# A change to a kernel

A Trainium2 kernel in Tile. Each change is traced through the code before it is run; then its result is given, and at the end why.

## The inputs

From the reference program:

~~~python
D_MODEL = 1024
BATCH = 1
SEQ = 1024
DEPTH = 2
GRID_W = 64
CHUNK = 128
Q_BLOCK = 128
D_A = D_MODEL // 2
H_A = 8
HD_A = D_A // H_A
D_B = D_MODEL // 2
HEAD_DIM = 64
H_B = D_B // HEAD_DIM
KV_HEADS = 2
Q_PER_KV = H_B // KV_HEADS
D_KV = KV_HEADS * HEAD_DIM
ROPE_AXIS_DIM = HEAD_DIM // 2
ROPE_THETA = 10000.0
EPS = 1e-6
SPLITS = (D_A, D_A, D_A, D_B, D_KV, D_KV, D_B)
D_IN = sum(SPLITS)
D_MIX = D_A + D_B
DEPTH_2 = 1
N_MIXERS = 4
NORM_EPS = 1e-6
GLA_HEADS = 4
GLA_DK = D_MODEL // 2
GLA_DV = D_MODEL
GLA_RANK = 16
GLA_TAU = 16.0
GLA_CHUNK = 64
GLA_IN = 2 * GLA_DK + 2 * GLA_DV + GLA_RANK
RWKV_HEAD = 64
RWKV_HEADS = D_MODEL // RWKV_HEAD
RWKV_DECAY_RANK = 64
RWKV_A_RANK = 64
RWKV_GATE_RANK = 128
RWKV_GN_EPS = 64e-5
RWKV_SHIFT_MIXES = 6
SB_HEADS = 16
SB_HEAD_DIM = D_MODEL // SB_HEADS
SB_BLOCK = 128
ML_HEADS = 4
ML_DK = D_MODEL // 2
ML_DV = D_MODEL
ML_CHUNK = 64
ML_IN = 2 * ML_DK + 2 * ML_DV + 2 * ML_HEADS
FFN_DIM = 2816
CONV_WIDTH = 3
def setup_inputs(seed=0):
    out = dict(first_inputs(seed))
    for name, value in second_inputs(seed + 1).items():
        if name != "x":
            out[name + "_2"] = value
    return out
def setup_inputs(seed=0):
    import zlib
    import numpy as np
    out = dict(_drawn_inputs(seed))
    spreads = {}
    factors = {'ln_a_b': 2.915,
     'q_norm_g': 8.0,
     'k_norm_g': 8.0,
     'l0_norm1_2': 3.939,
     'l0_gla_b_alpha_2': 3.648,
     'l0_gla_out_norm_2': 8.0,
     'l0_norm2_2': 6.1,
     'l0_ffn_conv_b_2': 6.28,
     'final_norm_2': 2.891}
    for name, (base, spread) in spreads.items():
        noise = np.random.default_rng([zlib.crc32(name.encode()), seed]).standard_normal(out[name].shape)
        drawn = base * np.exp(spread * noise) if base else spread * noise
        out[name] = jnp.asarray(drawn.astype(out[name].dtype))
    for name, factor in factors.items():
        out[name] = (out[name] * factor).astype(out[name].dtype)
    return out
~~~

## The kernel

This version passes the check below. Parts that the changes do not touch are left out, as marked.

~~~python
from contextlib import ExitStack
import numpy as np
import concourse.bass as bass
import concourse.tile as tile
from concourse import mybir
F32 = mybir.dt.float32
F32R = mybir.dt.float32r
U32 = mybir.dt.uint32
AF = mybir.ActivationFunctionType
ALU = mybir.AluOpType
AX = mybir.AxisListType
PSUM = bass.MemoryType.PSUM
DRAM = bass.MemoryType.DRAM
EPS = 1e-6
NT = 8
KT = 8
FT = 22
N_WARM = 20
ALPHA, SB = 4, 1
FG, DEC = 2, 0
HP = 10
GU, PU, YU, LAG = 2, 1, 7, 3
HO = 50
TB, TM = 16, 2
NU = (1, 2, 3)
TG = ["tr", "tr", "o", "tr", "tr", "o"]
MAP = {0: (0, 1), 2: (0,), 4: (1,), 6: (0,), 8: (1,)}
MIDS = (4,)
OWN = (90,)
W5 = (87, 88, 91, 92, 93)
def build(tc, a):
    nc = tc.nc
    seq = [0]
    def T(pool, shape, tag, dt=F32, bufs=None):
        seq[0] += 1
        return pool.tile(shape, dt, tag=tag, name=f"{tag}_{seq[0]}", bufs=bufs)
    def opened(stack, name, side="left"):
        return stack.enter_context(tc.tile_pool(name=name, bufs=1, side=side, reuse_waits="tile"))
    def opened_psum(stack, name):
        return stack.enter_context(tc.tile_pool(name=name, bufs=1, space=PSUM, reuse_waits="tile"))
    def tt(out, in0, in1, op, eng=None):
        (eng or nc.vector).tensor_tensor(out=out, in0=in0, in1=in1, op=op)
    def stt(out, in0, scalar, in1, op0, op1):
        nc.vector.scalar_tensor_tensor(out=out, in0=in0, scalar=scalar, in1=in1, op0=op0, op1=op1)
    def mm(out, lhsT, rhs, start, stop):
        nc.tensor.matmul(out, lhsT, rhs, start=start, stop=stop)
    def act(out, in_, func, **kw):
        nc.scalar.activation(out=out, in_=in_, func=func, **kw)
    def load(out, in_):
        nc.sync.dma_start(out=out, in_=in_)
    def split(hi, lo, src, on_act=False):
        if on_act:
            nc.scalar.copy(hi, src)
        else:
            nc.vector.tensor_copy(hi, src)
        tt(lo, src, hi, ALU.subtract)
    top = ExitStack()
    top.enter_context(tc.manual_schedule(engines={mybir.EngineType.PE}))
    cst = opened(top, "cst")
    dram = top.enter_context(tc.tile_pool(name="dram", bufs=1, space=DRAM))
    ident = T(cst, [128, 128], "ident")
    load(ident, a["cst"][:, 0:128])
    identr = T(cst, [128, 128], "identr", F32R)
    nc.vector.tensor_copy(identr, ident)
    nhalf = T(cst, [128, 8], "nhalf")
    nc.vector.memset(nhalf, -0.5)
    def rstd_of(ss, n=1):
        v = T(cst, [128, n], f"ve{n}", bufs=4)
        nc.vector.tensor_scalar(out=v, in0=ss, scalar1=EPS, scalar2=None, op0=ALU.add)
        r = T(cst, [128, n], f"rs{n}", bufs=4)
        tt(r, v, nhalf[:, 0:n], ALU.pow, nc.gpsimd)
        return r
    def bcast(p, src, n, tag, bufs=1):
        t = T(p, [128, n], tag, bufs=bufs)
        load(t, src.broadcast_to([128, n]))
        return t
    xpool = opened(top, "xpool")
    def big(i, dt=F32R):
        return T(xpool, [128, 8192], f"X{i}", dt)
    def hT_half(i):
        return big(i).rearrange("p (s k t) -> p s k t", s=2, k=KT)
    class Weights:
        def __init__(self, names, p, p5, n5):
            self.p, self.p5, self.n5 = p, p5, n5
            self.chunks = [a[m][i] for m in names for i in range(a[m].shape[0])]
            self.done = []
            self.at = 0
        def get(self, n=1, ahead=4, on_act=False):
            i, self.at = self.at, self.at + n
            self.fill(ahead, on_act)
            return self.done[i:i + n]
        def fill(self, ahead, on_act=False):
            while len(self.done) < min(self.at + ahead, len(self.chunks)):
                i = len(self.done)
                if i in OWN:
                    raw = T(self.own, [128, 1024], "raw2")
                else:
                    raw = T(self.p, [128, 1024], "raw", bufs=2)
                load(raw, self.chunks[i])
                if i < 62 and (i - 62) % 8 > 2 or i in W5:
                    w = T(self.p5, [128, 2, 1024], "w5", F32R, bufs=5)
                else:
                    w = T(self.p, [128, 2, 1024], "w", F32R, bufs=3)
                split(w[:, 0], w[:, 1], raw, on_act)
                self.done.append(w)
    def to_T(src, dst, c0, ps_pool, n, k0=0, tag="tr"):
        for j in range(0, n, 4):
            ps = T(ps_pool, [128, 4, 128], tag, bufs=2 if tag == "tr" else 1)
            for k in range(4):
                nc.tensor.transpose(ps[:, k], src[:, (j + k) * 128:(j + k + 1) * 128], ident)
            split(dst[:, 0, k0 + j:k0 + j + 4, c0:c0 + 128],
                  dst[:, 1, k0 + j:k0 + j + 4, c0:c0 + 128], ps, on_act=True)
    def norm_scale(xt, xn, g, junk=None):
        ss = T(cst, [128, 1], "ss", bufs=4)
        act(xn if junk is None else junk, xt, AF.Square, scale=1.0 / 32, accum_out=ss)
        r = rstd_of(ss)
        stt(xn, xt, r, g, ALU.mult, ALU.mult)
    def steps3(ps, L, R, ks, first, last):
        for k in ks:
            mm(ps, L(k, 0), R(k, 0), k == first, False)
            mm(ps, L(k, 0), R(k, 1), False, False)
            mm(ps, L(k, 1), R(k, 0), False, k == last)
    def mm3(ps, L, R, n):
        steps3(ps, L, R, range(n), 0, n - 1)
    def stat(hT, t):
        h, c = hT[t // 4], (t % 4) * 128
        return lambda k, s: h[:, s, k, c:c + 128]
    def wcols(ws, ncol):
        per = 1024 // ncol
        v = [w.rearrange("p s (k c) -> p s k c", c=ncol) for w in ws]
        return lambda k, s: v[k // per][:, s, k % per, :]
    def tok(src, t):
        return src[t * 128:(t + 1) * 128, :]
    class Norms:
        def __init__(self, src, g, tile=None, ps_pool=None, ahead=2):
            self.src, self.g, self.tile, self.ps, self.ahead = src, g, tile, ps_pool, ahead
            self.raw, self.ready, self.at, self.hT = [], [], 0, []
        def fetch(self, xt=None):
            xt = self.tile("xt") if xt is None else xt
            load(xt, tok(self.src, len(self.raw)))
            self.raw.append(xt)
        def start(self, xn=None, junk=None):
            t = len(self.ready)
            if t < NT:
                if t == len(self.raw):
                    self.fetch()
                xn = self.tile("xn") if xn is None else xn
                norm_scale(self.raw[t], xn, self.g, junk)
                self.ready.append(xn)
        def turn(self, j, tag="tr"):
            if self.at % 4 == 0 and j == 0:
                self.hT.append(hT_half(self.at // 4))
            t = self.at
            to_T(self.ready[t][:, 512 * j:], self.hT[t // 4], (t % 4) * 128, self.ps, 4, 4 * j, tag)
            self.at += j
        def next(self):
            if self.at == NT:
                return
            while len(self.ready) < min(NT, self.at + self.ahead):
                self.start()
            self.turn(0)
            self.turn(1)
            self.start()
    x_cur = a["x"]
    sW = ExitStack()
    pW = opened(top, "pW")
    W = Weights(["w_in0", "w_out0", "w_in1", "w_out1", "gla_w_in", "gla_w_out", "w_up", "w_down"],
                pW, opened(sW, "pW5"), 94)
    g_pre = T(cst, [128, 1024], "gpre")
    norms = Norms(x_cur, g_pre)
    for l in range(2):
        sP = ExitStack()
        psL = opened_psum(sP, f"psA{l}")
        def tr(dt=F32):
            return T(psL, [128, 4, 128], "tr", dt, bufs=2)
        x_new = T(dram, [1024, 1024], f"x{l}")
        q_d = T(dram, [1024, 512], f"q{l}")
        y_d = T(dram, [1024, 512], f"y{l}")
        gb_d = T(dram, [512, 1024], f"gb{l}")
        sE = ExitStack()
        pE = opened(sE, f"pE{l}", "right")
        vn = [T(pE, [128, NT, 512], f"vn{s}", F32R) for s in range(2)]
        sN = ExitStack()
        pN = opened(sN, f"pN{l}", "right")
        norms.tile, norms.ps = lambda tag: T(pN, [128, 1024], tag, bufs=2), psL
        if l == 0:
            norms.fetch()
            load(g_pre, a["pre_g"][0:1, :].broadcast_to([128, 1024]))
            warm = tr()
            for _ in range(N_WARM):
                mm(warm[:, 0], ident, ident, True, True)
            norms.start()
            ws = W.get(4, 0, True)
            norms.start()
            norms.next()
        else:
            norms.start()
            norms.start()
            ws = W.get(4)
        hT = norms.hT
        lng = bcast(pE, a["ln_a_g"][l:l + 1, :], 512, "lng")
        lnb = bcast(pE, a["ln_a_b"][l:l + 1, :], 512, "lnb")
        sb = T(pE, [128, 8], "sb")
        load(sb, a["sb"][l])
        def token_block(ws, ncol, use, after=None, mid=None):
            for t in range(NT):
                ps = T(psL, [128, 512], "mm", bufs=6)[:, 0:ncol]
                for ks in (range(0, 4), range(4, KT)):
                    steps3(ps, stat(hT, t), wcols(ws, ncol), ks, 0, KT - 1)
                    if mid is not None and ks[0] == 0:
                        mid(t)
                use(t, ps)
                if after is not None:
                    after(t)
        def use_v(t, ps):
            st = T(pE, [128, 6], "bn", bufs=2)
            nc.vector.bn_stats(out=st, in_=ps)
            mv = T(pE, [128, 2], "mv", bufs=2)
            nc.vector.bn_aggr(out=mv, in_=st)
            r = rstd_of(mv[:, 1:2])
            v1 = T(pE, [128, 512], "t1", bufs=4)
            stt(v1, ps, mv[:, 0:1], lng, ALU.subtract, ALU.mult)
            stt(v1, v1, r, lnb, ALU.mult, ALU.add)
            split(vn[0][:, t], vn[1][:, t], v1, on_act=True)
# ... lines 225 to 230 left out
        def spatial(h):
            ps = T(psL, [128, 512], "mm", bufs=6)
            mm3(ps, lambda k, s: wsT[:, s, h * 128:h * 128 + 128],
                lambda k, s: vn[s][:, :, h * 64:h * 64 + 64], 1)
            act(yA[:, :, h * 64:h * 64 + 64], ps.rearrange("p (c d) -> p c d", d=64),
                AF.Identity, bias=sb[:, h:h + 1])
        late = []
        def use_g(t, ps):
            th = T(pE, [128, 512], "t1", bufs=4)
            act(th, ps, AF.Tanh, scale=0.5)
            stt(th, th, 1.0, ps, ALU.add, ALU.mult)
            late.append((t, th))
            if t >= 2:
                while late:
                    i, x = late.pop(0)
                    stt(yA[:, i], x, 0.5, yA[:, i], ALU.mult, ALU.mult)
        def after_g(t):
            if t == 1:
                for h in range(8):
                    spatial(h)
        token_block(W.get(4), 512, use_g, after_g)
        def use_u(t, ps):
            tt(yA[:, t], ps, yA[:, t], ALU.mult)
            load(tok(y_d, t), yA[:, t])
# ... lines 255 to 260 left out
        V = T(pR, [128, NT, 2, 192], "V", F32R)
# ... lines 262 to 299 left out
        def turn_k(t):
            kd = kds.pop(t)
            pk = tr(F32R)[:, 0:2]
            for s in range(2):
                nc.tensor.transpose(pk[:, s], kd[:, s], identr)
            for v in range(2):
                for e in range(2):
                    nc.scalar.copy(Kst[64 * e:64 * e + 64, :, v, t * 128:t * 128 + 128], pk[64 * v:64 * v + 64])
        token_block(W.get(2), 256, use_kv, lambda t: turn_k(t - 3) if t >= 3 else None)
        qTs, qss = {}, {}
        def use_q(t, ps):
            qr = T(pT, [128, 512], "t1", bufs=2)
            rope(qr, T(pT, [128, 512], "sq", bufs=2), T(pT, [128, 512], "qn", bufs=2), ps, 8, 0, t)
            if t == 0:
                qss[0] = T(pT, [128, 8, 2, 64], "qs", F32R)
                split_q(0, qr)
            else:
                load(tok(q_d, t), qr)
        def split_q(qt, q):
            split(qss[qt][:, :, 0], qss[qt][:, :, 1], q.rearrange("p (h d) -> p h d", d=64))
        def prep_turn(g):
            qt, kv = divmod(g, 2)
            qT = qTs[g] = T(pR, [128, 4, 128], "qT", F32R, bufs=2)
            pq = tr(F32R)
            for k in range(4):
                nc.tensor.transpose(pq[:, k], qss[qt][:, 4 * kv + k].rearrange("p s d -> p (s d)"), identr)
            nc.scalar.copy(qT, pq)
        token_block(W.get(4), 512, use_q, lambda t: kds and turn_k(min(kds)))
        ws = W.get(4)
        def gate_b(u, ps, th):
            hf, j = 1 - u // 4, u % 4
            for k in range(0, KT, 2):
                steps3(ps, wcols(ws[j:j + 1], 128), lambda k, s: hT[hf][:, s, k, :], range(k, k + 2), 0, KT - 1)
                if k < KT - 2:
                    yield
            act(th, ps, AF.Tanh, scale=0.5)
            stt(th, th, 1.0, ps, ALU.add, ALU.mult)
            load(gb_d[j * 128:(j + 1) * 128, hf * 512:hf * 512 + 512], th)
            yield
        for u in range(6):
            for _ in gate_b(u, T(psL, [128, 512], "mm", bufs=6), T(pT, [128, 512], "t1", bufs=2)):
                pass
            if u in (1, 2):
                prep_turn(u - 1)
        sT_.close()
        sP.close()
        sB = ExitStack()
        psL = opened_psum(sB, f"psB{l}")
        pB = opened(sB, f"pB{l}", "right")
        pQ = opened(sB, f"pQ{l}", "right")
        g_post = bcast(cst, a["post_g"][l:l + 1, :], 1024, "gpost")
        g_pre = bcast(cst, a["pre_g"][1:2, :] if l == 0 else a["norm1"], 1024, "gpre")
        XB = big(1, F32).rearrange("p (u k) -> p u k", u=8)
        qf, ya = XB[:, 7, 0:512], XB[:, 7, 512:1024]
        count = [0, 0]
        Ps, gbs, pos, yTs = {}, {}, {}, {}
        def prep_load(qt):
            gbs[qt] = T(pB, [128, 4, 128], "gb", bufs=2)
            for j in (0, 2):
                load(gbs[qt][:, j:j + 2], gb_d[128 * j:128 * j + 256, qt * 128:qt * 128 + 128]
                     .rearrange("(j p) t -> p j t", p=128))
            if qt:
                load(qf, tok(q_d, qt))
                qss[qt] = T(pQ, [128, 8, 2, 64], "qs", F32R)
                split_q(qt, qf)
        def scores(g):
            qt, kv = divmod(g, 2)
            sm = T(pQ, [128, 4], "sm", bufs=3)
            P = {}
            for hh in (0, 2, 1, 3):
                ps = T(psL, [128, 1024], "S", bufs=2)
                for c in range(2):
                    for s in range(2):
                        mm(ps[:, 512 * c:512 * c + 512], qTs[g][:, hh],
                           Kst[:, s, kv, 512 * c:512 * c + 512], s == 0, s == 1)
                    if c == 0:
                        yield
                nm = T(pQ, [128, 1], "nm", bufs=4)
                nc.vector.reduce_max(out=nm, in_=ps, axis=AX.X, negate=True)
                P[hh] = XB[:, count[1] % 7]
                count[1] += 1
                act(P[hh], ps, AF.Exp, bias=nm, accum_out=sm[:, hh:hh + 1])
                if hh == 3:
                    ri = T(pQ, [128, 4], "ri", bufs=3)
                    nc.vector.reciprocal(ri, sm)
                    rb = T(pQ, [128, 4, 64], "rb")
                    nc.vector.tensor_copy(rb, ri.unsqueeze(2).broadcast_to([128, 4, 64]))
                    Ps[g] = P, rb
                yield
        def turn(g, u):
            qt, kv = divmod(g, 2)
            P, rb = Ps[g]
            pr, k2 = divmod(u, 4)
            third = 8 * g + u < TB and (8 * g + u) % TM == TM - 1
            ptr = T(psL, [128, 4, 128], "o" if third else "tr", bufs=1 if third else 2)
            ptr = ptr.rearrange("p (k e) t -> p k e t", k=2)
            for k in range(2):
                for e in range(2):
                    kt = 2 * k2 + k
                    nc.tensor.transpose(ptr[:, k, e], P[pr + 2 * e][:, kt * 128:kt * 128 + 128], ident)
            PT = XA[:, count[0] % 8]
            count[0] += 1
            split(PT[:, 0], PT[:, 1], ptr, on_act=True)
            return PT
        def gate(g):
            qt, kv = divmod(g, 2)
            rb = Ps[g][1]
            pr_ = tr()[:, 0:2]
            for j in range(2):
                nc.tensor.transpose(pr_[:, j], rb[:, 2 * j:2 * j + 2].rearrange("p h d -> p (h d)"), ident)
            gr = gbs[qt][:, 2 * kv:2 * kv + 2]
            stt(gr, gr, 0.5, pr_, ALU.mult, ALU.mult)
        def attend(g, u, PT):
            qt, kv = divmod(g, 2)
            pr, k2 = divmod(u, 4)
            if k2 == 0:
                pos[pr] = T(psL, [128, 512], "po", bufs=1)[:, 0:256]
            po = pos[pr]
            for k in range(2):
                kt = 2 * k2 + k
                for s in range(2):
                    mm(po, V[:, kt, kv, pr * 64:pr * 64 + 128], PT[:, s, k].rearrange("p h t -> p (h t)"),
                       kt == 0 and s == 0, kt == 7 and s == 1)
            if k2 == 3:
                mine, other = slice(64 * pr, 64 * pr + 64), slice(64 - 64 * pr, 128 - 64 * pr)
                ol = T(pB, [128, 256], "ol")
                with tc.high_priority(HO):
                    nc.scalar.copy(ol[mine], po[other])
                    tt(ol[mine], po[mine], ol[mine], ALU.add)
                gr = gbs[qt][mine, 2 * kv:2 * kv + 2]
                tt(gr, ol[mine].rearrange("p (j t) -> p j t", j=2), gr, ALU.mult)
                if kv == 1 and pr == 1:
                    yb = yTs[qt, 1] = T(pB, [128, 2, 4, 128], "yb", F32R)
                    split(yb[:, 0], yb[:, 1], gbs.pop(qt), on_act=True)
        def turn_ya(qt):
            load(ya, tok(y_d, qt))
            yTs[qt, 0] = T(pB, [128, 2, 4, 128], "ya", F32R)
            to_T(ya, yTs[qt, 0], 0, psL, 4)
        def project(qt):
            xt = T(pB, [128, 1024], "xt")
            load(xt, tok(x_cur, qt))
            tmp = T(pB, [128, 1024], "tmp")
            ss = T(cst, [128, 2], "ss2", bufs=2)
            for c in range(2):
                ps = T(psL, [128, 512], "o", bufs=1) if qt < NT - 2 + (c == 0) else T(psL, [128, 1024], "S", bufs=2)[:, 0:512]
                for k in range(KT):
                    steps3(ps, lambda k, s: yTs[qt, k // 4][:, s, k % 4, :], wcols(wo[4 * c:4 * c + 4], 512),
                           [k], 0, KT - 1)
                    if k < KT - 1:
                        yield
                sl = slice(512 * c, 512 * c + 512)
                act(tmp[:, sl], ps, AF.Square, scale=1.0 / 32, accum_out=ss[:, c:c + 1])
                tt(tmp[:, sl], ps, g_post[:, sl], ALU.mult)
                if c == 1:
                    s = T(cst, [128, 1], "ss", bufs=4)
                    tt(s, ss[:, 0:1], ss[:, 1:2], ALU.add)
                    r = rstd_of(s)
                    stt(xt, tmp, r, xt, ALU.mult, ALU.add)
                    load(tok(x_new, qt), xt)
                yield
        wo = W.get(8, 0)
        units = [gate_b(6, T(psL, [128, 512], "o", bufs=1), T(pB, [128, 1024], "xt")[:, 0:512]),
                 gate_b(7, T(psL, [128, 512], "po", bufs=1), T(pB, [128, 1024], "tmp")[:, 0:512])]
        for i, _ in enumerate(scores(0)):
            next(units[i // 4])
        XA = big(0).rearrange("p (u s k h t) -> p u s k h t", u=8, s=2, k=2, h=2)
        prep_load(0)
        norms = Norms(x_new, g_pre, ps_pool=psL)
        lag, queue, stepped = [], [], [None]
        def step(*ks):
            if queue and stepped[0] != (g, u) and queue[0][1] % 8 in ks:
                next(queue[0][0])
                stepped[0] = g, u
                queue[0][1] += 1
                if queue[0][1] == 16:
                    queue.pop(0)
        for g in range(2 * NT):
            qt, kv = divmod(g, 2)
            nxt = scores(g + 1) if g + 1 < 2 * NT else iter(())
            if kv == 0 and qt + 1 < NT:
# ... lines 480 to 482 left out
            for u in range(8):
                if kv == 0 and u == 2 and qt > 0:
                    queue.append([project(qt - 1), 0])
                PT = turn(g, u)
                next(nxt, None)
                if u == GU:
                    gate(g)
                if u == PU and g + 2 < 2 * NT:
                    prep_turn(g + 2)
                step(1, 2, 3, 4, 5, 6, 7)
                if kv == 1 and u == YU:
                    turn_ya(qt)
                lag.append((g, u, PT))
                if len(lag) > LAG:
                    attend(*lag.pop(0))
                step(0)
                if g == 2 * NT - 1 and u in NU:
                    i = NU.index(u) + 1
                    norms.fetch(XB[:, i])
                    norms.start(XB[:, i], XB[:, 3 if i < 3 else 4])
        queue.append([project(NT - 1), 0])
        while lag:
            attend(*lag.pop(0))
        tags = iter(TG)
        for p, n in queue:
            for i in range(n, 16):
                if p is queue[-1][0]:
                    for j in MAP.get(i, ()):
                        norms.turn(j, next(tags))
                next(p)
        sB.close()
# ... lines 514 to 519 left out
    W.own = pY
# ... lines 521 to 534 left out
    was = T(pG, [128, 8, 128], "kk", F32R)
    def f4(dt=F32):
        return T(pG4, [128, NT, 128], "f4", dt, bufs=5)
    def pair():
        return T(W.p5, [128, 2, 1024], "w5", F32R, bufs=5)
    def f3(ps, L, R, start=True, stop=True):
        mm(ps, L[0], R[0], start, False)
        mm(ps, L[0], R[1], False, False)
        mm(ps, L[1], R[0], False, stop)
    norms.tile, norms.ps = lambda tag: f4().rearrange("p t i -> p (t i)"), psG
    norms.start()
    norms.start()
    on = bcast(cst, a["gla_out_norm"], 1024, "gpost")
    def gmm(n=512, tag="mm"):
        return T(psG, [128, 512], tag, bufs=2)[:, 0:n]
    def split_alpha():
        wal = f4()
        load(wal, a["w_alpha_down"])
        nc.vector.tensor_copy(was, wal)
        w4, r4 = (x.rearrange("p k (b u i) -> p k b u i", u=2, i=16) for x in (was, wal))
        tt(w4[:, :, :, 1], r4[:, :, :, 1], w4[:, :, :, 0], ALU.subtract)
        wu = f4().rearrange("p t i -> p (t i)")[:, 0:512]
        load(wu, a["w_alpha_up"])
        nc.vector.tensor_copy(wup, wu)
        nc.vector.tensor_scalar(out=wu, in0=wu, scalar1=cols[:, 0:1], scalar2=None, op0=ALU.mult)
        stt(wup, wup, cols[:, 1:2], wu, ALU.mult, ALU.add)
    def alpha_low():
        for hf in range(2):
            ps = gmm()
            for k in range(KT):
                for s in range(2):
                    mm(ps, was[:, k], hT[hf][:, s, k, :], k == 0 and s == 0, k == KT - 1 and s == 1)
            sl = aT[:, hf * 512:hf * 512 + 512]
            act(sl, ps, AF.Identity, bias=cols[:, 2:3])
            tt(sl[64:96], ps[64:96], sl[64:96], ALU.subtract)
    ch = lambda x: x.rearrange("p t (c i) -> p t c i", c=2)
    def decays(h):
        z = T(psG, [128, NT, 128], "big")
        flat = lambda x: x.rearrange("p t i -> p (t i)")
        bl = T(pG, [128, NT, 1], "bl")
        bs, ep, en = f4(), f4(), f4()
        parts = [slice(4 * hf, 4 * hf + 4) for hf in range(2)]
        for hf, ts_ in enumerate(parts):
            mm(flat(z[:, ts_]), wup[:, h * 128:h * 128 + 128], aT[:, hf * 512:hf * 512 + 512], True, True)
        act(bs, z, AF.Abs)
        act(bs, bs, AF.Exp, scale=-1.0)
        act(bs, bs, AF.Ln, bias=1.0)
# ... lines 582 to 590 left out
        act(bl, bl, AF.Exp, scale=1.0 / 16)
# ... lines 592 to 594 left out
    def chunks(h, v, rs, kT, sT, qq, gd):
        S = Sp = None
        for t in range(NT):
# ... lines 598 to 604 left out
            if t < NT - 1:
                with tc.high_priority(HP):
# ... lines 607 to 611 left out
                    S = Sn
# ... lines 613 to 622 left out
    ws = W.get(2, 1)
    hT = norms.hT
    for h in range(4):
# ... lines 626 to 628 left out
        def of(x):
            return lambda t: [x[:, s, 128 * t:128 * t + 128] for s in range(2)]
        def v(t):
            return [vs[t // 4][:, s, t % 4] for s in range(2)]
        for t in range(NT):
# ... lines 634 to 636 left out
            for half in range(2):
                steps3(ps, stat(hT, t), wcols(ws, 256), range(4 * half, 4 * half + 4), 0, KT - 1)
                if half == 0 and (t == 6 if h == 0 else t == DEC):
                    dec = decays(h)
            split(*v(t), ps, on_act=True)
            if h == 0:
                if t:
                    norms.next()
                if t == ALPHA:
                    split_alpha()
        ep, en, gd = dec
        kk = T(pG, [128, NT, 128], "kk")
        ke = f4()
        ws = W.get(1, 2)
        for hf in range(2):
            ps = gmm().rearrange("p (t i) -> p t i", t=4)
            mm3(ps.rearrange("p t i -> p (t i)"), wcols(ws, 128), lambda k, s: hT[hf][:, s, k, :], KT)
            ts_ = slice(4 * hf, 4 * hf + 4)
            tt(kk[:, ts_], ps, en[:, ts_], ALU.mult)
            n = 4 - hf
            ts_ = slice(4 * hf, 4 * hf + n)
            tt(ke[:, ts_], kk[:, ts_], gd[:, ts_].broadcast_to([128, n, 128]), ALU.mult)
        sT = f4()
        nc.gpsimd.memset(sT, 0.0)
        sp = T(pG, [128, 2, 1024], "sp", F32R)
        sc = T(psG, [128, NT, 128], "big")
        def score(hf):
            ts_ = slice(4 * hf, 4 * hf + 4)
            for i in range(4 * hf, 4 * hf + 4):
                mm(sc[:, i], kk[:, i], qq[:, i], True, True)
            nc.vector.copy_predicated(sT[:, ts_], mask.bitcast(U32).unsqueeze(1).broadcast_to([128, 4, 128]), sc[:, ts_])
            split(halves(sp)[:, 0, ts_], halves(sp)[:, 1, ts_], sT[:, ts_], on_act=True)
        qq = T(cst, [128, 1024], "gpre").rearrange("p (t i) -> p t i", t=NT)
        qp, kp = pair(), pair()
        halves = lambda x: x.rearrange("p s (t i) -> p s t i", t=NT)
        ws = W.get(1, 2)
        for hf in range(2):
            ps = gmm().rearrange("p (t i) -> p t i", t=4)
            mm3(ps.rearrange("p t i -> p (t i)"), wcols(ws, 128), lambda k, s: hT[hf][:, s, k, :], KT)
            ts_ = slice(4 * hf, 4 * hf + 4)
            if hf == 1:
                score(0)
            stt(qq[:, ts_], ps, 128.0 ** -0.5, ep[:, ts_], ALU.mult, ALU.mult)
            split(halves(qp)[:, 0, ts_], halves(qp)[:, 1, ts_], qq[:, ts_], on_act=True)
            n = 4 - hf
            pt = T(psG, [128, 4, 128], "tr", bufs=2)[:, 0:n]
            for k in range(n):
                nc.tensor.transpose(pt[:, k], ke[:, 4 * hf + k], ident)
            ts_ = slice(4 * hf, 4 * hf + n)
            split(halves(kp)[:, 0, ts_], halves(kp)[:, 1, ts_], pt, on_act=True)
        rs = []
        run = chunks(h, v, rs, of(kp), of(sp), of(qp), gd)
        ws = W.get(2, 3 if h == 3 else 1)
        for t in range(NT):
# ... lines 691 to 700 left out
            act(r_, ps, AF.Tanh, scale=0.5)
            stt(r_, r_, 1.0, ps, ALU.add, ALU.mult)
            if t >= NT - 7 + len(MIDS) - 1:
                next(run)
            if h == 3 and t == 4:
                y0 = f4().rearrange("p t i -> p (t i)")
                load(y0, tok(y_d, 0))
            elif h == 3 and t > 5:
                to_T(y0[:, 512 * (t - 6):], yTs[0][t - 6], 0, psG, 4)
    sG.close()
    pH = opened(sH, "pH", "right")
    psH = opened_psum(sH, "psH")
    g_pre = bcast(cst, a["norm2"], 1024, "gpre")
    hT = [hT_half(0), hT_half(1)]
    wo = W.get(8, 0)
    def turn_y(t):
        y = yrs.pop(t)
        yTs[t] = [T(pH, [128, 2, 4, 128], f"yT{j}", F32R, bufs=2) for j in range(2)]
        for j in range(2):
            to_T(y[:, 512 * j:], yTs[t][j], 0, psH, 4)
            yield
    def turn_x(t):
        xn = T(pH, [128, 1024], "xn", bufs=3)
        norm_scale(xts.pop(t), xn, g_pre)
        for j in (0, 4):
            to_T(xn[:, 128 * j:], hT[t // 4], (t % 4) * 128, psH, 4, j)
            yield
    xts, yrs = {}, {}
    for t in range(NT):
        for i in range(max(t, 1), min(t + 2, NT - 1) + 1):
            if i not in yTs and i not in yrs:
                yrs[i] = T(pH, [128, 1024], "yr", bufs=2)
                nc.scalar.dma_start(out=yrs[i], in_=tok(y_d, i))
        ty = turn_y(t + 1) if t + 1 < NT else iter(())
        tx = turn_x(t - 1) if t else iter(())
        xt = xts[t] = T(pH, [128, 1024], "xt", bufs=3)
        load(xt, tok(x_cur, t))
        for c in range(2):
            ps = T(psH, [128, 512], "mm", bufs=4)
            for half in range(2):
                steps3(ps, lambda k, s: yTs[t][k // 4][:, s, k % 4, :], wcols(wo[4 * c:4 * c + 4], 512),
                       range(4 * half, 4 * half + 4), 0, KT - 1)
                for step in ((), (tx,), (ty, tx), (ty,))[2 * c + half]:
                    next(step, None)
            sl = slice(512 * c, 512 * c + 512)
            tt(xt[:, sl], xt[:, sl], ps, ALU.add)
            if t == NT - 1 and c == 0:
                W.fill(3)
        load(tok(x_new, t), xt)
    xn = T(cst, [128, 1024], "gpost")
    norm_scale(xts[NT - 1], xn, g_pre)
    sH.close()
    sW.close()
    x_cur = x_new
    sF = ExitStack()
    pF = opened(sF, "pF", "right")
    gs = T(pF, [128, FT, 1024], "gs")
    cw = T(pF, [128, 2 * FT, 3], "cw")
    load(cw, a["conv_w"])
    cb = T(pF, [128, 2 * FT], "cb")
    load(cb, a["conv_b"])
    sU = ExitStack()
    pU = opened(sU, "pU", "right")
    psU = opened_psum(sU, "psU")
    cv = {}
    def up_mm(ps, w, hf):
        mm3(ps[:, 512 * hf:512 * hf + 512], w, lambda k, s: hT[hf][:, s, k, :], KT)
    def up_use(n, ps):
        i, g = divmod(n, 2)
        j = i + FT * g
        c = cv[g] = T(pU, [128, 1024], f"c{g}")
        act(c, ps, AF.Identity, scale=cw[:, j, 2:3], bias=cb[:, j:j + 1])
        stt(c[:, 1:], ps[:, :1023], cw[:, j, 1:2], c[:, 1:], ALU.mult, ALU.add)
        stt(c[:, 2:], ps[:, :1022], cw[:, j, 0:1], c[:, 2:], ALU.mult, ALU.add)
        if g == 1:
            th = T(pU, [128, 1024], "th")
            act(th, cv[0], AF.Tanh, scale=0.5)
            stt(th, th, 1.0, cv[0], ALU.add, ALU.mult)
            stt(gs[:, i], th, 0.5, cv[1], ALU.mult, ALU.mult)
    def gsplit(n):
        gT = gX[:, n % 4]
        split(gT[:, 0], gT[:, 1], gs[:, n % FT])
        return gT
    first = [(wcols(W.get(1, 2), 128), T(psU, [128, 1024], "u", bufs=3)) for _ in range(3)]
    for hf in range(2):
        for n, (w, ps) in enumerate(first):
            up_mm(ps, w, hf)
            if hf == 0 and n == 1:
                to_T(xn, hT[1], 384, psU, KT)
            if hf == 1:
                up_use(n, ps)
    for n in range(3, 2 * FT):
        w = wcols(W.get(1, 2), 128)
        ps = T(psU, [128, 1024], "u", bufs=3)
        up_mm(ps, w, 0)
        if n == 2 * FT - 1:
            gX = big(0).rearrange("p (u s k) -> p u s k", u=4, s=2)
            gTs = [gsplit(k) for k in range(2)]
        up_mm(ps, w, 1)
        up_use(n, ps)
    sU.close()
    sD = ExitStack()
    pD = opened(sD, "pD", "right")
    psD = opened_psum(sD, "psD")
    acc = big(1, F32).rearrange("p (t c) -> p t c", t=NT)
    load(acc, x_cur.rearrange("(t p) c -> p t c", p=128))
    gf = bcast(cst, a["final_norm"], 1024, "gpre")
    n = 0
    last = 4
    order = (6, 7, 0, 1, 2, 3, 4, 5)
    ssd = T(pD, [128, 2, NT], "ssd")
    rs = {}
    def rstd_last(t):
        ss = T(cst, [128, 1], "ss", bufs=4)
        tt(ss, ssd[:, 0, t:t + 1], ssd[:, 1, t:t + 1], ALU.add)
        rs[t] = rstd_of(ss)
    def finish(t):
        act(acc[:, t, 0:512], acc[:, t, 0:512], AF.Identity, scale=rs[t])
        yield
        stt(acc[:, t, 512:], acc[:, t, 512:], rs[t], gf[:, 512:], ALU.mult, ALU.mult)
        load(tok(a["out"], t), acc[:, t])
        yield
    for c in range(2):
        ps = [T(psD, [128, 512], f"d{t}") for t in range(NT)]
        gT, ww = {}, {}
        def down(t, ks):
            steps3(ps[t], lambda k, s: gT[k][:, s, t * 128:t * 128 + 128], lambda k, s: ww[k][:, s], ks, 0, FT - 1)
# ... lines 828 to 852 left out
    for _ in finish(order[-1]):
# ... lines 854 to 858 left out
def _rope_tables():
    inv = np.float32(10000.0) ** (-np.arange(0, 32, 2, dtype=np.float32) / np.float32(32))
    s = np.arange(1024)
    row, col = (s // 64).astype(np.float32), (s % 64).astype(np.float32)
    ar, ac = row[:, None] * inv[None, :], col[:, None] * inv[None, :]
    cos = np.concatenate([np.cos(ar), np.cos(ar), np.cos(ac), np.cos(ac)], 1)
    sin = np.concatenate([-np.sin(ar), np.sin(ar), -np.sin(ac), np.sin(ac)], 1)
    t = np.stack([cos, sin]).astype(np.float32).reshape(2, 8, 128, 64)
    return np.ascontiguousarray(t.transpose(2, 0, 1, 3))
def _constants():
    i = np.arange(128)
    low = (i == 33) | (i >= 96)
    cols = np.stack([low, 1 - 2 * low, (i >= 32) & (i < 64)], 1)
    return np.concatenate([np.eye(128), i[:, None] <= i[None, :], cols], 1).astype(np.float32)
def _cols(w, n):
    k, c = w.shape[0] // 128, w.shape[1] // n
    per = 1024 // n
    return w.reshape(k // per, per, 128, c, n).transpose(3, 0, 2, 1, 4).reshape(c * (k // per), 128, 1024)
# ... lines 877 to 886 left out
        ws = f["spatial_w"][l].transpose(2, 0, 1).reshape(1, 128, 1024)
# ... lines 888 to 899 left out
    up, bias = f["l0_gla_w_alpha_up_2"], f["l0_gla_b_alpha_2"][None]
# ... lines 901 to 904 left out
    up = f["l0_ffn_w_up_2"]
# ... lines 906 to 912 left out
def kernel(**inputs):
# ... lines 914 to 917 left out
    aps = {k: nc.dram_tensor(k, v.shape, mybir.dt.from_np(v.dtype), kind="ExternalInput").ap()
           for k, v in arrays.items()}
    aps["out"] = nc.dram_tensor("out", (1024, 1024), F32, kind="ExternalOutput").ap()
# ... lines 921 to 925 left out
~~~

## The check

Each version is built for the chip and then run in the instruction-level simulator with its race detector on. The run must end, and the outputs must be finite and agree with the reference within bounds. A version can fail by a data race, a semaphore race, a deadlock, NaN or inf, wrong values, a read of memory that it has not written, or a refusal by the build. The simulator fills memory that was never written with NaN and refuses most reads of bytes that still belong to an earlier tile. Tile gives a tile its slot at its first write; tiles of one tag take their slots in the order in which the code first writes them, while other ready work may be reordered; a deadlock over slots is found when the kernel is built.

## Change 1, to the kernel above

~~~diff
--- before.py
+++ after.py
@@ -15,7 +15,7 @@
 NT = 8
 KT = 8
 FT = 22
-N_WARM = 20
+N_WARM = 10
 ALPHA, SB = 4, 1
 FG, DEC = 2, 0
 HP = 10
@@ -75,10 +75,14 @@
         load(t, src.broadcast_to([128, n]))
         return t
     xpool = opened(top, "xpool")
-    def big(i, dt=F32R):
-        return T(xpool, [128, 8192], f"X{i}", dt)
+    def quarter(i, dt=F32R):
+        return T(xpool, [128, 4096], f"X{i}", dt)
+    def hT_quarter(i):
+        return quarter(i).rearrange("p (s k t) -> p s k t", s=2, k=4)
     def hT_half(i):
-        return big(i).rearrange("p (s k t) -> p s k t", s=2, k=KT)
+        return [hT_quarter(2 * i), hT_quarter(2 * i + 1)]
+    def feat(h):
+        return lambda k, s: h[k // 4][:, s, k % 4, :]
     class Weights:
         def __init__(self, names, p, p5, n5):
             self.p, self.p5, self.n5 = p, p5, n5
@@ -124,7 +128,7 @@
         steps3(ps, L, R, range(n), 0, n - 1)
     def stat(hT, t):
         h, c = hT[t // 4], (t % 4) * 128
-        return lambda k, s: h[:, s, k, c:c + 128]
+        return lambda k, s: h[k // 4][:, s, k % 4, c:c + 128]
     def wcols(ws, ncol):
         per = 1024 // ncol
         v = [w.rearrange("p s (k c) -> p s k c", c=ncol) for w in ws]
@@ -151,7 +155,7 @@
             if self.at % 4 == 0 and j == 0:
                 self.hT.append(hT_half(self.at // 4))
             t = self.at
-            to_T(self.ready[t][:, 512 * j:], self.hT[t // 4], (t % 4) * 128, self.ps, 4, 4 * j, tag)
+            to_T(self.ready[t][:, 512 * j:], self.hT[t // 4][j], (t % 4) * 128, self.ps, 4, 0, tag)
             self.at += j
         def next(self):
             if self.at == NT:
@@ -164,7 +168,7 @@
     x_cur = a["x"]
     sW = ExitStack()
     pW = opened(top, "pW")
-    W = Weights(["w_in0", "w_out0", "w_in1", "w_out1", "gla_w_in", "gla_w_out", "w_up", "w_down"],
+    W = Weights(["w_in0", "w_out0", "w_in1", "w_out1", "gla_w_in", "gla_w_out", "w_down"],
                 pW, opened(sW, "pW5"), 94)
     g_pre = T(cst, [128, 1024], "gpre")
     norms = Norms(x_cur, g_pre)
@@ -189,6 +193,13 @@
             warm = tr()
             for _ in range(N_WARM):
                 mm(warm[:, 0], ident, ident, True, True)
+            wide = [T(psL, [128, 512], "mm", bufs=6) for _ in range(2)]
+            for _ in range(3):
+                mm(wide[0], identr, identr.unsqueeze(1).broadcast_to([128, 4, 128]), True, True)
+            for _ in range(2):
+                for e in range(2):
+                    r = identr[64 * e:64 * e + 64]
+                    mm(wide[e], r, r.unsqueeze(1).broadcast_to([64, 4, 128]), True, True)
             norms.start()
             ws = W.get(4, 0, True)
             norms.start()
@@ -329,7 +340,7 @@
         def gate_b(u, ps, th):
             hf, j = 1 - u // 4, u % 4
             for k in range(0, KT, 2):
-                steps3(ps, wcols(ws[j:j + 1], 128), lambda k, s: hT[hf][:, s, k, :], range(k, k + 2), 0, KT - 1)
+                steps3(ps, wcols(ws[j:j + 1], 128), feat(hT[hf]), range(k, k + 2), 0, KT - 1)
                 if k < KT - 2:
                     yield
             act(th, ps, AF.Tanh, scale=0.5)
@@ -349,8 +360,8 @@
         pQ = opened(sB, f"pQ{l}", "right")
         g_post = bcast(cst, a["post_g"][l:l + 1, :], 1024, "gpost")
         g_pre = bcast(cst, a["pre_g"][1:2, :] if l == 0 else a["norm1"], 1024, "gpre")
-        XB = big(1, F32).rearrange("p (u k) -> p u k", u=8)
-        qf, ya = XB[:, 7, 0:512], XB[:, 7, 512:1024]
+        XB = [x[:, j] for x in (quarter(i, F32).rearrange("p (u k) -> p u k", u=4) for i in (2, 3)) for j in range(4)]
+        qf, ya = XB[7][:, 0:512], XB[7][:, 512:1024]
         count = [0, 0]
         Ps, gbs, pos, yTs = {}, {}, {}, {}
         def prep_load(qt):
@@ -376,7 +387,7 @@
                         yield
                 nm = T(pQ, [128, 1], "nm", bufs=4)
                 nc.vector.reduce_max(out=nm, in_=ps, axis=AX.X, negate=True)
-                P[hh] = XB[:, count[1] % 7]
+                P[hh] = XB[count[1] % 7]
                 count[1] += 1
                 act(P[hh], ps, AF.Exp, bias=nm, accum_out=sm[:, hh:hh + 1])
                 if hh == 3:
@@ -397,7 +408,7 @@
                 for e in range(2):
                     kt = 2 * k2 + k
                     nc.tensor.transpose(ptr[:, k, e], P[pr + 2 * e][:, kt * 128:kt * 128 + 128], ident)
-            PT = XA[:, count[0] % 8]
+            PT = XA[count[0] % 8]
             count[0] += 1
             split(PT[:, 0], PT[:, 1], ptr, on_act=True)
             return PT
@@ -462,7 +473,8 @@
                  gate_b(7, T(psL, [128, 512], "po", bufs=1), T(pB, [128, 1024], "tmp")[:, 0:512])]
         for i, _ in enumerate(scores(0)):
             next(units[i // 4])
-        XA = big(0).rearrange("p (u s k h t) -> p u s k h t", u=8, s=2, k=2, h=2)
+        XA = [x[:, j] for x in (quarter(i).rearrange("p (u s k h t) -> p u s k h t", u=4, s=2, k=2, h=2)
+                                for i in (0, 1)) for j in range(4)]
         prep_load(0)
         norms = Norms(x_new, g_pre, ps_pool=psL)
         lag, queue, stepped = [], [], [None]
@@ -498,8 +510,8 @@
                 step(0)
                 if g == 2 * NT - 1 and u in NU:
                     i = NU.index(u) + 1
-                    norms.fetch(XB[:, i])
-                    norms.start(XB[:, i], XB[:, 3 if i < 3 else 4])
+                    norms.fetch(XB[i])
+                    norms.start(XB[i], XB[3 if i < 3 else 4])
         queue.append([project(NT - 1), 0])
         while lag:
             attend(*lag.pop(0))
@@ -563,7 +575,7 @@
             ps = gmm()
             for k in range(KT):
                 for s in range(2):
-                    mm(ps, was[:, k], hT[hf][:, s, k, :], k == 0 and s == 0, k == KT - 1 and s == 1)
+                    mm(ps, was[:, k], feat(hT[hf])(k, s), k == 0 and s == 0, k == KT - 1 and s == 1)
             sl = aT[:, hf * 512:hf * 512 + 512]
             act(sl, ps, AF.Identity, bias=cols[:, 2:3])
             tt(sl[64:96], ps[64:96], sl[64:96], ALU.subtract)
@@ -650,7 +662,7 @@
         ws = W.get(1, 2)
         for hf in range(2):
             ps = gmm().rearrange("p (t i) -> p t i", t=4)
-            mm3(ps.rearrange("p t i -> p (t i)"), wcols(ws, 128), lambda k, s: hT[hf][:, s, k, :], KT)
+            mm3(ps.rearrange("p t i -> p (t i)"), wcols(ws, 128), feat(hT[hf]), KT)
             ts_ = slice(4 * hf, 4 * hf + 4)
             tt(kk[:, ts_], ps, en[:, ts_], ALU.mult)
             n = 4 - hf
@@ -672,7 +684,7 @@
         ws = W.get(1, 2)
         for hf in range(2):
             ps = gmm().rearrange("p (t i) -> p t i", t=4)
-            mm3(ps.rearrange("p t i -> p (t i)"), wcols(ws, 128), lambda k, s: hT[hf][:, s, k, :], KT)
+            mm3(ps.rearrange("p t i -> p (t i)"), wcols(ws, 128), feat(hT[hf]), KT)
             ts_ = slice(4 * hf, 4 * hf + 4)
             if hf == 1:
                 score(0)
@@ -711,7 +723,8 @@
     pH = opened(sH, "pH", "right")
     psH = opened_psum(sH, "psH")
     g_pre = bcast(cst, a["norm2"], 1024, "gpre")
-    hT = [hT_half(0), hT_half(1)]
+    A11, A12, A22 = (hT_quarter(i) for i in range(3))
+    S1f, S3f = (quarter(3, F32).rearrange("p (s k t) -> p s k t", s=2, k=4)[:, s] for s in range(2))
     wo = W.get(8, 0)
     def turn_y(t):
         y = yrs.pop(t)
@@ -719,12 +732,42 @@
         for j in range(2):
             to_T(y[:, 512 * j:], yTs[t][j], 0, psH, 4)
             yield
+    def four_T(src, ps_pool):
+        ps = T(ps_pool, [128, 4, 128], "tr", bufs=2)
+        for k in range(4):
+            nc.tensor.transpose(ps[:, k], src[:, k * 128:(k + 1) * 128], ident)
+        return ps
+    def quarters(t, xn, ps_pool):
+        if t < 4:
+            for j, A in enumerate((A11, A12)):
+                to_T(xn[:, 512 * j:], A, t * 128, ps_pool, 4)
+                yield
+            return
+        c = slice((t - 4) * 128, (t - 3) * 128)
+        p21 = four_T(xn, ps_pool)
+        tt(S3f[:, :, c], A11[:, 0, :, c], p21, ALU.subtract)
+        nc.scalar.copy(S1f[:, :, c], p21)
+        tt(S3f[:, :, c], S3f[:, :, c], A11[:, 1, :, c], ALU.add)
+        yield
+        p22 = four_T(xn[:, 512:], ps_pool)
+        split(A22[:, 0, :, c], A22[:, 1, :, c], p22, on_act=True)
+        tt(S1f[:, :, c], S1f[:, :, c], p22, ALU.add)
+        yield
     def turn_x(t):
         xn = T(pH, [128, 1024], "xn", bufs=3)
         norm_scale(xts.pop(t), xn, g_pre)
-        for j in (0, 4):
-            to_T(xn[:, 128 * j:], hT[t // 4], (t % 4) * 128, psH, 4, j)
-            yield
+        yield from quarters(t, xn, psH)
+    raws = {}
+    def up_load(p):
+        raws[p] = [T(pF, [128, 1024], "rawx", bufs=2) if p % 2 else T(W.p, [128, 1024], "raw", bufs=2)
+                   for _ in range(2)]
+        for i in range(2):
+            load(raws[p][i], a["w_up"][2 * p + 1 - i])
+    def w_pair(i):
+        if i in (3, 5) or i > 5 and i % 4 == 1:
+            return T(pU, [128, 2, 1024], "wx", F32R)
+        return T(W.p, [128, 2, 1024], "w", F32R, bufs=3)
+    ops = {}
     xts, yrs = {}, {}
     for t in range(NT):
         for i in range(max(t, 1), min(t + 2, NT - 1) + 1):
@@ -745,16 +788,18 @@
             sl = slice(512 * c, 512 * c + 512)
             tt(xt[:, sl], xt[:, sl], ps, ALU.add)
             if t == NT - 1 and c == 0:
-                W.fill(3)
+                up_load(0)
+                ops[0] = [w_pair(0)]
+                split(ops[0][0][:, 0], ops[0][0][:, 1], raws[0][0], on_act=True)
         load(tok(x_new, t), xt)
     xn = T(cst, [128, 1024], "gpost")
     norm_scale(xts[NT - 1], xn, g_pre)
     sH.close()
     sW.close()
     x_cur = x_new
+    g_d = T(dram, [FT * 128, 1024], "gs")
     sF = ExitStack()
     pF = opened(sF, "pF", "right")
-    gs = T(pF, [128, FT, 1024], "gs")
     cw = T(pF, [128, 2 * FT, 3], "cw")
     load(cw, a["conv_w"])
     cb = T(pF, [128, 2 * FT], "cb")
@@ -762,47 +807,166 @@
     sU = ExitStack()
     pU = opened(sU, "pU", "right")
     psU = opened_psum(sU, "psU")
-    cv = {}
-    def up_mm(ps, w, hf):
-        mm3(ps[:, 512 * hf:512 * hf + 512], w, lambda k, s: hT[hf][:, s, k, :], KT)
-    def up_use(n, ps):
-        i, g = divmod(n, 2)
-        j = i + FT * g
-        c = cv[g] = T(pU, [128, 1024], f"c{g}")
-        act(c, ps, AF.Identity, scale=cw[:, j, 2:3], bias=cb[:, j:j + 1])
-        stt(c[:, 1:], ps[:, :1023], cw[:, j, 1:2], c[:, 1:], ALU.mult, ALU.add)
-        stt(c[:, 2:], ps[:, :1022], cw[:, j, 0:1], c[:, 2:], ALU.mult, ALU.add)
-        if g == 1:
-            th = T(pU, [128, 1024], "th")
-            act(th, cv[0], AF.Tanh, scale=0.5)
-            stt(th, th, 1.0, cv[0], ALU.add, ALU.mult)
-            stt(gs[:, i], th, 0.5, cv[1], ALU.mult, ALU.mult)
+    S1, S2, S3 = (T(pU, [128, 2, 4, 512], f"S{i}", F32R) for i in range(1, 4))
+    def up_ops(p):
+        r1, r2 = raws.pop(p)
+        lo, hi = slice(0, 512), slice(512, 1024)
+        w = ops.setdefault(p, [])
+        if not w:
+            w.append(w_pair(3 * p))
+            split(w[0][:, 0], w[0][:, 1], r1, on_act=True)
+        t23 = T(pU, [128, 1024], "t23")
+        tt(t23[:, hi], r2[:, hi], r2[:, lo], ALU.subtract, nc.gpsimd)
+        tt(r2[:, lo], r2[:, lo], r1[:, lo], ALU.subtract, nc.gpsimd)
+        tt(t23[:, lo], r2[:, hi], r2[:, lo], ALU.subtract, nc.gpsimd)
+        tt(r1[:, hi], r1[:, hi], t23[:, lo], ALU.subtract, nc.gpsimd)
+        for src in (r2, t23):
+            w.append(w_pair(3 * p + len(w)))
+            split(w[-1][:, 0], w[-1][:, 1], src, on_act=True)
+        w.append(T(pU, [128, 2, 512], "w4", F32R, bufs=2))
+        split(w[3][:, 0], w[3][:, 1], r1[:, hi], on_act=True)
+    def product(ps, p, i, half, A, first, last=True):
+        w = ops[p][i]
+        c = 512 * half
+        for k in range(4):
+            L = [w[:, s, c + 128 * k:c + 128 * k + 128] for s in range(2)]
+            R = [A[:, s, k, :] for s in range(2)]
+            for n, (x, y) in enumerate(((0, 0), (0, 1), (1, 0))):
+                nc.tensor.matmul(ps, L[x], R[y], start=first and k == n == 0, stop=k == 3 and n == 2,
+                                 skip_group_check=True)
+    def bank(tag):
+        return T(psU, [128, 512], tag, bufs=3)
+    st = {}
+    t1, t2 = slice(0, 512), slice(512, 1024)
+    def add(x, ps):
+        tt(x, x, ps, ALU.add)
+    def P1(p):
+        s = st[p] = {"a": bank("a"), "up": T(pU, [128, 1024], "up", bufs=2)}
+        product(s["a"], p, 0, 0, A11, True)
+        nc.scalar.copy(s["up"][:, t1], s["a"])
+    def P2(p):
+        b = bank("b")
+        product(b, p, 0, 1, A12, True)
+        add(st[p]["up"][:, t1], b)
+    def P5(p):
+        s = st[p]
+        s["c"], s["gate"] = bank("b"), T(pU, [128, 1024], "gate", bufs=2)
+        product(s["c"], p, 1, 0, S1, True)
+        nc.scalar.copy(s["gate"][:, t2], s["c"])
+    def P6(p):
+        s = st[p]
+        product(s["a"], p, 2, 0, S2, False)
+        nc.scalar.copy(s["gate"][:, t1], s["a"])
+    def P3(p):
+        s = st[p]
+        product(s["c"], p, 1, 1, S4, False)
+        add(s["gate"][:, t1], s.pop("c"))
+    def P7(p):
+        s = st[p]
+        product(s["a"], p, 2, 1, S3, False)
+        add(s["gate"][:, t2], s["a"])
+    def P4(p):
+        s = st[p]
+        product(s["a"], p, 3, 0, A22, False)
+        nc.scalar.copy(s["up"][:, t2], s["a"])
     def gsplit(n):
-        gT = gX[:, n % 4]
-        split(gT[:, 0], gT[:, 1], gs[:, n % FT])
+        raw = T(pF, [128, 1024], "rawx", bufs=2)
+        load(raw, tok(g_d, n % FT))
+        gT = gX[n % 4]
+        split(gT[:, 0], gT[:, 1], raw, on_act=True)
         return gT
-    first = [(wcols(W.get(1, 2), 128), T(psU, [128, 1024], "u", bufs=3)) for _ in range(3)]
-    for hf in range(2):
-        for n, (w, ps) in enumerate(first):
-            up_mm(ps, w, hf)
-            if hf == 0 and n == 1:
-                to_T(xn, hT[1], 384, psU, KT)
-            if hf == 1:
-                up_use(n, ps)
-    for n in range(3, 2 * FT):
-        w = wcols(W.get(1, 2), 128)
-        ps = T(psU, [128, 1024], "u", bufs=3)
-        up_mm(ps, w, 0)
-        if n == 2 * FT - 1:
-            gX = big(0).rearrange("p (u s k) -> p u s k", u=4, s=2)
-            gTs = [gsplit(k) for k in range(2)]
-        up_mm(ps, w, 1)
-        up_use(n, ps)
+    def conv(u, j, tag):
+        c = T(cst, [128, 1024], tag)
+        act(c, u, AF.Identity, scale=cw[:, j, 2:3], bias=cb[:, j:j + 1])
+        stt(c[:, 1:], u[:, :1023], cw[:, j, 1:2], c[:, 1:], ALU.mult, ALU.add)
+        stt(c[:, 2:], u[:, :1022], cw[:, j, 0:1], c[:, 2:], ALU.mult, ALU.add)
+        return c
+    def gated(p):
+        g = conv(st[p].pop("gate"), p, "gpre")
+        th = st[p]["th"] = T(pU, [128, 1024], "th")
+        act(th, g, AF.Tanh, scale=0.5)
+        stt(th, th, 1.0, g, ALU.add, ALU.mult)
+    def stored(p):
+        s = st.pop(p)
+        c = conv(s["up"], FT + p, "gpost")
+        stt(s["th"], s["th"], 0.5, c, ALU.mult, ALU.mult)
+        load(tok(g_d, p), s["th"])
+        del ops[p]
+    up_ops(0)
+    up_load(1)
+    P1(0)
+    P2(0)
+    up_ops(1)
+    for _ in quarters(NT - 1, xn, psU):
+        pass
+    P1(1)
+    P2(1)
+    for p in range(2):
+        b = bank("b")
+        product(b, p, 3, 0, A22, True)
+        nc.scalar.copy(st[p]["up"][:, t2], b)
+    pairs = [slice(0, 2), slice(2, 4)]
+    def split_sum(S, k, f):
+        split(S[:, 0, k], S[:, 1, k], f, on_act=True)
+    for k in pairs:
+        split_sum(S1, k, S1f[:, k])
+    tmp = [x.rearrange("p (k t) -> p k t", k=2) for x in (T(cst, [128, 1024], "gpre"), T(pU, [128, 1024], "th"))]
+    for s2, k in zip(tmp, pairs):
+        tt(s2, S1f[:, k], A11[:, 0, k], ALU.subtract)
+        tt(s2, s2, A11[:, 1, k], ALU.subtract)
+        split_sum(S2, k, s2)
+    for k in pairs:
+        split_sum(S3, k, S3f[:, k])
+    S4 = hT_quarter(3)
+    for s2, k in zip(tmp, pairs):
+        tt(s2, A12[:, 0, k], s2, ALU.subtract)
+        tt(s2, s2, A12[:, 1, k], ALU.add)
+        split_sum(S4, k, s2)
+    def sum21(p):
+        add(st[p]["up"][:, t2], st[p]["a"])
+    P5(0)
+    P5(1)
+    P6(0)
+    P7(0)
+    sum21(0)
+    P3(0)
+    gated(0)
+    stored(0)
+    up_load(2)
+    P6(1)
+    P7(1)
+    sum21(1)
+    up_ops(2)
+    P3(1)
+    gated(1)
+    stored(1)
+    for p in range(2, FT):
+        if p + 1 < FT:
+            up_load(p + 1)
+        P1(p)
+        P2(p)
+        P5(p)
+        if p > 2:
+            P4(p - 1)
+            stored(p - 1)
+        P6(p)
+        if p + 1 < FT:
+            up_ops(p + 1)
+        else:
+            W.fill(2, True)
+        P3(p)
+        P7(p)
+        gated(p)
+    gX = [x[:, u] for x in (quarter(i).rearrange("p (u s k) -> p u s k", u=2, s=2) for i in (0, 1))
+          for u in range(2)]
+    gTs = [gsplit(k) for k in range(2)]
+    P4(FT - 1)
+    stored(FT - 1)
     sU.close()
     sD = ExitStack()
     pD = opened(sD, "pD", "right")
     psD = opened_psum(sD, "psD")
-    acc = big(1, F32).rearrange("p (t c) -> p t c", t=NT)
+    acc = T(pD, [128, NT, 1024], "acc")
     load(acc, x_cur.rearrange("(t p) c -> p t c", p=128))
     gf = bcast(cst, a["final_norm"], 1024, "gpre")
     n = 0
~~~

### Trace

1. Hunks in order.
 - `N_WARM` goes from 20 to 10.
 - `big` becomes `quarter` (tags X0..X3, [128, 4096], 16 KiB each). `hT_half`, `feat`, `stat`, `Norms.turn` follow.
 - `w_up` leaves `Weights`.
 - Warm-up adds two "mm" tiles and F32R matmuls, some over 64 rows.
 - `gate_b`, `alpha_low` and the k and q products read through `feat`.
 - `XB` (X2, X3) and `XA` (X0, X1) become lists.
 - Before the output projection: `A11, A12, A22` (X0..X2) and `S1f, S3f` (X3), with `four_T`, `quarters`, `up_load`, `w_pair`.
 - `gs` moves to DRAM (`g_d`). The up projection becomes a seven-product scheme with PSUM tags "a" (3), "b" (3), "tr" (2).
 - `gX` takes X0 and X1; `acc` moves to `pD`.

2. Warm-up. `identr` is written by `nc.vector.tensor_copy(identr, ident)` before use. The moving operand [128,4,128] holds 512 columns, one bank. The 64-row matmuls go to `wide[e]`, so row tile 0 and row tile 64 use separate banks, which the PSUM page of the Trainium skill asks for. Nothing reads these tiles. Nothing suspicious remains here.

3. Layout of hT. `turn` writes `self.hT[t // 4][j]` with k0 = 0 and four feature blocks; `stat` reads `h[k // 4][:, s, k % 4, c:c + 128]`. For k = 5 that is quarter 1, block 1, which j = 1 wrote from columns 512 and up. Consistent. Readers in left-out lines cannot be checked.

4. Are the lists `XB` and `XA` one tile per quarter? `XB = [x[:, j] for x in (quarter(i, F32).rearrange(...) for i in (2, 3)) for j in range(4)]`: the inner generator calls `quarter` once for i = 2 and once for i = 3, and j slices that same x. Two tiles, eight units. `XA` and `gX` have the same form. Units 0..7 index correctly, `XB[7]` being split into `qf` and `ya`.

5. Algebra of the products. `r1` is chunk 2p+1 (up) and `r2` chunk 2p (gate), matching the old `divmod(n, 2)`. `up_ops` forms T3 = B22−B12, T1 = B12−B11, T2 = B22−T1 and B21−T2, with `r1` split into `w[0]` before its upper half is overwritten. Bank "a" gathers P1+P6+P7 and then P4; "c" gathers P5+P3. The t1 gate is (P1+P6)+(P5+P3), and the t2 gate is P5+(P1+P6+P7). The t2 up is P1+P6+P7+A22(B21−T2). For p = 0 and 1, `sum21` adds "a" to the stored A22 product. These are the right identities given S1 = A21+A22, S2 = S1−A11, S3 = A11−A21, S4 = A12−S2.

6. PSUM in that phase: 3 "a" + 3 "b" + 2 "tr" = 8 banks. P6 with `start` False adds where P1 set the bits, and no other group opens in that bank meanwhile. Eight fit.

7. Slots for weights. "wx" has one slot: i = 3 is last read in P2(1), before i = 5 is needed in P6(1). For p = 2, i = 6, 7, 8 take "w" slots freed by P3(0), P7(0) and P3(1), all ahead of P6(2) on PE. For p = 3, 9 goes to "wx" and 10, 11 to slots freed by P2(2), P3(2) or P7(2). No cycle appears, and `w4` with two slots frees after the A22 product of p−2.

8. The X3 tiles. The line is:
 `S1f, S3f = (quarter(3, F32).rearrange("p (s k t) -> p s k t", s=2, k=4)[:, s] for s in range(2))`
 How many tiles does it make? Here `quarter(3, F32)` stands in the element expression, not in the iterable, so it is evaluated anew for s = 0 and for s = 1. Unlike step 4, this calls `T(xpool, [128, 4096], "X3", F32)` twice. `S1f` is half 0 of one tile and `S3f` is half 1 of another. Their shared tag X3 lives in `xpool`, opened with `bufs=1`, and `quarter` passes no `bufs`: one slot for two tiles.

9. Do their lifetimes overlap? Run `quarters(4, xn, psH)`, reached through `turn_x(4)` at t = 5:
 - `p21 = four_T(xn, ps_pool)` takes one of the two "tr" slots.
 - `tt(S3f[:, :, c], A11[:, 0, :, c], p21, ALU.subtract)` is the first write in X3, so the `S3f` tile takes the slot once the older GLA quarter is released.
 - `nc.scalar.copy(S1f[:, :, c], p21)` is the first write of the other tile and needs the same slot. It waits for the release of `S3f`.
 - The release of `S3f` follows its last accessor, `split_sum(S3, k, S3f[:, k])`, far down in the up phase.

10. Can that accessor be reached while the copy waits? It needs the `S3f` writes for t = 5, 6, 7, each of which needs a fresh `p21`. The copy into `S1f` still has to read `p21` of t = 4, so that "tr" slot stays held. `p22` of t = 4 takes the other; `tt(S1f[:, :, c], S1f[:, :, c], p22, ALU.add)` is stuck behind the copy, so it stays held too. The next transpose on PE has no "tr" slot, and PE keeps program order under `manual_schedule`. So `S3f` never gets its remaining writes, its last read never happens, its slot is never released, and the copy never runs. The cycle is closed.

11. Would another order escape? If the `S1f` tile took the slot first, `S3f` would wait for its release, after the `S1f` reads in the S1 and S2 blocks. Those need t = 5..7 as well, and `p21` of t = 4 would be held by the waiting `S3f` subtraction. The cycle remains. A silent sharing of bytes is ruled out, since a slot passes on only after release.

12. Remaining places. `S4 = hT_quarter(3)` is a third X3 tile, written after all `S1f` and `S3f` reads; it adds nothing to the cycle. `acc` costs 32 KiB in `pD` while the 88 KiB `gs` is gone. `pU` holds 48 + 8 + 8 + 4 + 8 + 8 + 4 = 88 KiB and `pF` about 9 KiB, below the former total of about 101 KiB. `g_d` rows are stored by `stored(p)` before `gsplit` loads them.

13. Weighing. Indices, algebra, banks and weight slots hold up. One fault is certain on every schedule: `S1f` and `S3f` are two live tiles of tag X3 with a single slot, and neither can be released before the other is written. The forecast is a deadlock over slots, found at build time.

Verdict before the run: it deadlocks (chance of passing: 4 in 100).

### Result

The version deadlocked.

~~~text
DeadlockException: Deadlock detected!
Tile raw_2493_15225 (needed by I-15227, InstDMACopy from kernel.py::50) is waiting for a slot of tag 'raw' of pool 'pW' (bufs=2); all of that tag's slots are held by raw_2447_14907, raw_2448_14908.
Tile w_2449_14911 (needed by I-14912, InstTensorCopy from kernel.py::53) is waiting for a slot of tag 'w' of pool 'pW' (bufs=3); all of that tag's slots are held by w_2240_13712, w_2339_14193, w_2341_14198.
Tile rawx_2503_15299 (needed by I-15301, InstDMACopy from kernel.py::50) is waiting for a slot of tag 'rawx' of pool 'pF' (bufs=2); all of that tag's slots are held by rawx_2466_14992, rawx_2467_14993.
Tile X3_2336_14189 (needed by I-14714, InstTensorCopy from kernel.py::749) is waiting for a slot of tag 'X3' of pool 'xpool' (bufs=1); all of that tag's slots are held by X3_2337_14190.
Tile tr_2426_14759 (needed by I-14760, InstMatmult from kernel.py::114) is waiting for a slot of tag 'tr' of pool 'psH' (bufs=2); all of that tag's slots are held by tr_2420_14708, tr_2425_14739.
If the tiles on a line above must be live at the same time, raise bufs= for their tag or give some of them another tag.
  line 1085, in kernel: with tile.TileContext(nc) as tc:
~~~

## Trying a fix

Steps 8 to 10 found this fault: `X3_2336_14189` waits for the single 'X3' slot, held by `X3_2337_14190`, because `quarter(3, F32)` runs twice; the 'tr' line is the held `p21` and `p22`. One call, sliced twice, supplies both halves without more space.

~~~diff
--- before.py
+++ after.py
@@ -725,5 +725,6 @@
     g_pre = bcast(cst, a["norm2"], 1024, "gpre")
     A11, A12, A22 = (hT_quarter(i) for i in range(3))
-    S1f, S3f = (quarter(3, F32).rearrange("p (s k t) -> p s k t", s=2, k=4)[:, s] for s in range(2))
+    sums = quarter(3, F32).rearrange("p (s k t) -> p s k t", s=2, k=4)
+    S1f, S3f = sums[:, 0], sums[:, 1]
     wo = W.get(8, 0)
     def turn_y(t):
~~~

One X3 tile of 16 KiB now holds both sums, so the copy into `S1f` needs no second slot. Its release precedes the first write of `S4`, and the waits on 'raw', 'w' and 'rawx' follow from the same stall. Recounted, the 'w' and 'wx' slots rotate without a cycle and PSUM stays at eight banks. Left-out readers, space totals and the numerical bounds of the seven-product scheme remain as smaller risks. Chance of passing: 84 in 100.

The patched version passed the check.

The pass confirms that one X3 tile serves both sums, that the 'raw', 'w' and 'rawx' waits hid no second deadlock, and that the rest of the change, left-out readers included, meets the check's bounds; the patched version was not run on a chip. It cures the fault. It gives up no part of the change, and no other printed place needs mending. `S4` still takes X3 only after the last use of both sums.

## Why change 1 failed

The deciding rule is that a slot passes on only after its tile's release; it comes from the check's slot rule and the message. Before the change, `hT = [hT_half(0), hT_half(1)]` made one tile per tag, X0 and X1, so no tag of `xpool` had two tiles live at once here.

The two sums are written together for each token tile from 4 to 7 and read only afterwards, so they have to be live together. As views of one tile they share one first write and one release.

On a chip. The build stops while the instructions are being ordered, so no program exists and nothing reaches a chip.

The trace in hindsight. Step 8 decided it, by placing `quarter(3, F32)` in the element expression, against step 4, where the inner generator makes one tile per quarter. Steps 9 and 10 then gave the closed cycle; by tile numbering one `turn_y(6)` tile (tr_2424) stood between `p21` and `p22` and was already released. Recounts agree: 3 + 3 + 2 = 8 banks, 88 KiB in `pU`, about 9 KiB in `pF`. The pass of the patched version settles the doubts of steps 3, 5, 7 and 12 as far as the simulator goes.

To carry over. When a change makes several views with a generator or comprehension, check whether the allocating call stands in the element expression or in the iterable, and count the tiles it makes against the tag's `bufs` over their joint lifetime.
